# A change to a kernel

A Trainium2 kernel in Tile. Each change is traced through the code before it is run; then its result is given, and at the end why.

## The inputs

From the reference program:

~~~python
D_MODEL = 1024
BATCH = 1
SEQ = 256
DEPTH = 2
HEAD_DIM = 64
ROT_DIM = HEAD_DIM // 4
ROPE_THETA = 500000.0
QBLOCK = 128
EPS = 1e-6
MLA_HEADS = 8
MLA_Q_RANK = 256
MLA_KV_RANK = 128
MLA_NOPE = 64
MLA_ROPE = 32
MLA_V = 64
DIL_GROUPS = ((128, 1), (512, 4), (2048, 16))
DIL_HEADS = 4
DSA_HEADS = 8
IDX_HEADS = 8
IDX_DIM = 64
TOPK_MAX = 256
IN_SIZES = (MLA_Q_RANK, MLA_KV_RANK, MLA_ROPE,
            3 * DIL_HEADS * HEAD_DIM, 3 * DIL_HEADS * HEAD_DIM, 3 * DIL_HEADS * HEAD_DIM,
            DSA_HEADS * HEAD_DIM, HEAD_DIM, HEAD_DIM, IDX_HEADS * IDX_DIM, IDX_DIM, IDX_HEADS)
C_IN = sum(IN_SIZES)
N_BRANCH = 3
N_GROUPS = 4
EXPERTS_PER_GROUP = 8
N_EXPERTS = N_GROUPS * EXPERTS_PER_GROUP
TOP_K_SUB = 2
D_EXPERT = 256
kernel_name = "hybrid_mla_dilated_dsa_hmoe_deepnorm"
F32 = jnp.float32
_drawn_inputs = setup_inputs
def setup_inputs(seed: int = 0) -> dict:
    key = jax.random.key(seed)
    ks = jax.random.split(key, 24)
    L, D = DEPTH, D_MODEL
    beta = (8 * DEPTH) ** -0.25
    def nrm(k, shape, scale):
        return jax.random.normal(k, shape, F32) * scale
    return {
        "x": nrm(ks[0], (BATCH, SEQ, D), 1.0),
        "w_in": nrm(ks[1], (L, D, C_IN), D ** -0.5),
        "q_norm_g": 1.0 + nrm(ks[2], (L, MLA_Q_RANK), 0.01),
        "w_uq": nrm(ks[3], (L, MLA_Q_RANK, MLA_HEADS * (MLA_NOPE + MLA_ROPE)), MLA_Q_RANK ** -0.5),
        "kv_norm_g": 1.0 + nrm(ks[4], (L, MLA_KV_RANK), 0.01),
        "w_ukv": nrm(ks[5], (L, MLA_KV_RANK, MLA_HEADS * (MLA_NOPE + MLA_V)), MLA_KV_RANK ** -0.5),
        "w_gate": nrm(ks[6], (L, D, N_BRANCH * D), D ** -0.5),
        "b_gate": nrm(ks[7], (L, N_BRANCH * D), 0.01),
        "w_a": nrm(ks[8], (L, MLA_HEADS * MLA_V, D), beta * (MLA_HEADS * MLA_V) ** -0.5),
        "w_b": nrm(ks[9], (L, DIL_HEADS * HEAD_DIM, D), beta * (DIL_HEADS * HEAD_DIM) ** -0.5),
        "w_c": nrm(ks[10], (L, DSA_HEADS * HEAD_DIM, D), beta * (DSA_HEADS * HEAD_DIM) ** -0.5),
        "w_o": nrm(ks[11], (L, D, D), beta * D ** -0.5),
        "ln1_g": 1.0 + nrm(ks[12], (L, D), 0.01),
        "ln1_b": nrm(ks[13], (L, D), 0.01),
        "w_group": nrm(ks[14], (L, D, N_GROUPS), D ** -0.5),
        "b_group": nrm(ks[15], (L, N_GROUPS), 0.01),
        "w_sub": nrm(ks[16], (L, D, N_EXPERTS), D ** -0.5),
        "b_sub": nrm(ks[17], (L, N_EXPERTS), 0.01),
        "w1": nrm(ks[18], (L, N_EXPERTS, D, D_EXPERT), D ** -0.5),
        "w3": nrm(ks[19], (L, N_EXPERTS, D, D_EXPERT), D ** -0.5),
        "w2": nrm(ks[20], (L, N_EXPERTS, D_EXPERT, D), beta * D_EXPERT ** -0.5),
        "ln2_g": 1.0 + nrm(ks[21], (L, D), 0.01),
        "ln2_b": nrm(ks[22], (L, D), 0.01),
    }
def setup_inputs(seed=0):
    import zlib
    import numpy as np
    out = dict(_drawn_inputs(seed))
    spreads = {}
    factors = {'q_norm_g': 8.0,
     'kv_norm_g': 8.0,
     'b_gate': 8.0,
     'ln1_g': 3.029,
     'ln1_b': 2.994,
     'b_group': 7.02,
     'b_sub': 8.0,
     'ln2_g': 3.394,
     'ln2_b': 3.534}
    for name, (base, spread) in spreads.items():
        noise = np.random.default_rng([zlib.crc32(name.encode()), seed]).standard_normal(out[name].shape)
        drawn = base * np.exp(spread * noise) if base else spread * noise
        out[name] = jnp.asarray(drawn.astype(out[name].dtype))
    for name, factor in factors.items():
        out[name] = (out[name] * factor).astype(out[name].dtype)
    return out
~~~

## The kernel

This version passes the check below. Parts that the changes do not touch are left out, as marked.

~~~python
import math
from contextlib import ExitStack
import numpy as np
import concourse.bass as bass
import concourse.tile as tile
from concourse import mybir
from concourse._compat import with_exitstack
F32 = mybir.dt.float32
F32R = mybir.dt.float32r
BF = mybir.dt.bfloat16
I32 = mybir.dt.int32
AF = mybir.ActivationFunctionType
# ... lines 13 to 15 left out
P = 128
# ... lines 17 to 23 left out
ALPHA = float((2 * L) ** 0.25)
NEG = -1.0e30
# ... lines 26 to 31 left out
SEC = {"A": (0, 416), "B0": (416, 928), "V0": (928, 1184), "B1": (1184, 1696), "V1": (1696, 1952),
       "B2": (1952, 2464), "V2": (2464, 2720), "C1": (2720, 3232), "CK": (3232, 3360), "C2": (3360, 3872), "CI": (3872, 3944)}
CHUNKS = [("A", 0, 416),
          ("C", 3536, 408), ("C", 3128, 408), ("C", 2720, 408),
          ("B0", 416, 512), ("B0", 928, 256),
          ("B1", 1184, 512), ("B1", 1696, 256),
# ... lines 38 to 44 stand in the diff
         "s": 3.0, "n": 1.5, "t": 1.2, "m": 2.5}
CW = {}
MW = {}
def constants():
    cols, masks = [], []
    def put(name, a, cols=cols, where=CW):
        a = np.asarray(a, np.float32)
        where[name] = (sum(c.shape[1] for c in cols), a.shape[1])
        cols.append(a)
    def mask(name, a):
        put(name, a, masks, MW)
    i = np.arange(P)
    put("ident", np.eye(P))
    t = np.arange(T)
    def rope(rot):
        inv = (np.float32(THETA) ** (-(np.arange(0, rot, 2, dtype=np.float32) / np.float32(rot)))).astype(np.float32)
        ang = (t.astype(np.float32)[:, None] * inv[None, :]).astype(np.float32)
        c = np.cos(ang.astype(np.float64))
        s = np.sin(ang.astype(np.float64))
        cc = np.concatenate([c, c], 1).reshape(NT, P, rot)
        ss = np.concatenate([-s, s], 1).reshape(NT, P, rot)
        return cc.transpose(1, 0, 2).reshape(P, -1), ss.transpose(1, 0, 2).reshape(P, -1)
    cp, sp = rope(16)
    cm, sm = rope(32)
    put("cp", cp)
    put("sp", sp)
    put("cm", cm)
    put("sm", sm)
    put("ones", np.ones((P, P)))
    put("iota", np.broadcast_to(np.arange(CAP), (P, CAP)))
    put("iota32", np.broadcast_to(np.arange(NE), (P, NE)))
    put("revg", np.broadcast_to(4.0 - np.arange(4), (P, 4)))
    causal = i[:, None] >= i[None, :]
    put("noncausal", np.where(causal, 0.0, 1.0))
    mask("ident", np.eye(P))
    mask("tri", (i[:, None] < i[None, :]))
    mask("ones", np.ones((P, P)))
    mask("causal", np.where(np.concatenate([causal | True, causal], 1), 0.0, NEG))
    put("diag", np.where(causal, 0.0, NEG))
    for g, (w, d) in enumerate(((128, 1), (512, 4), (2048, 16))):
        same = (i[:, None] - i[None, :]) % d == 0
        off = same & ((P + i[:, None] - i[None, :]) <= w)
        mask(f"b{g}", np.where(np.concatenate([off, same & causal], 1), 0.0, NEG))
    return np.concatenate(cols, 1), np.concatenate(masks, 1)
CONSTS, MASKS = constants()
class Slots:
    def __init__(self, pool, n):
        self.pool, self.n, self.i = pool, n, 0
        self.live, self.log, self.changed = 0, [], None
# ... lines 94 to 99 left out
    def tile(self, shape, dt, name):
        self.i += 1
        return self.pool.tile(shape, dt, tag="slot", name=f"{name}_{self.i}", bufs=self.n)
# ... lines 103 to 118 left out
        self.slots, self.n, self.home, self.i = slots, n, home, i
# ... lines 120 to 125 left out
class Ring:
    def __init__(self, nc, slots, plan):
        self.nc, self.slots, self.plan = nc, slots, plan
        self.queue, self.tiles, self.ends = [], {}, {}
        self.hold = True
        slots.changed = self.pump
    def add(self, key, shape, src):
        self.queue.append((key, shape, src))
    def fits(self, key):
        held, ends = self.plan
        now, end = len(self.slots.log), ends[key]
        use = np.array(held[max(0, now - 1):end + 1]) + 1
# ... lines 138 to 147 left out
        self.tiles[key] = t
# ... lines 149 to 151 left out
    def get(self, key):
        while key not in self.tiles:
            assert not self.plan or self.fits(self.queue[0][0]), key
            self.issue()
        return self.tiles[key]
# ... lines 157 to 168 left out
class Trunk:
    def __init__(self, tc, ctx, a, out, dbg=None, plan=None):
        self.tc, self.nc, self.a, self.out, self.dbg = tc, tc.nc, a, out, dbg or {}
        nc = self.nc
        E = ctx.enter_context
        self.cpool = E(tc.tile_pool(name="cpool", bufs=1))
        self.sp = E(tc.tile_pool(name="sp", bufs=1))
        self.ps = E(tc.tile_pool(name="ps", bufs=1, space=PSUM))
        self.slots = Slots(E(tc.tile_pool(name="slots", bufs=NSLOT)), NSLOT)
# ... lines 178 to 183 left out
        return self.sp.tile(shape, dt, tag=tag, name=f"{tag}_{self.n}", bufs=bufs)
    def bank(self):
        self.n += 1
        return self.ps.tile([P, 512], F32, tag="bank", name=f"bank_{self.n}", bufs=8)
    def c(self, name, i=None, w=None):
        o, n = CW[name]
        v = self.cst[:, o:o + n]
        return v if i is None else v[:, i * w:(i + 1) * w]
# ... lines 192 to 214 left out
    def setup(self):
# ... lines 216 to 218 left out
        self.cst = self.cpool.tile([P, nconst], F32, name="cst")
# ... lines 220 to 222 left out
        self.ident = self.c("ident")
        one = self.cpool.tile([P, 3], F32, name="one")
        nc.vector.memset(one[:, 2:3], EPS / ALPHA ** 2)
        nc.vector.memset(one[:, 0:1], 1.0)
        nc.vector.memset(one[:, 1:2], EPS)
        self.one, self.eps, self.eps2 = one[:, 0:1], one[:, 1:2], one[:, 2:3]
        self.rp = self.cpool.tile([P, NT, 8], F32, name="rp")
        nc.vector.memset(self.rp, 3.0e38)
        for l in range(L):
            self.plan_weights(l)
        for c in range(2):
            for h in range(2):
                self.ring.get((0, "in", c, h))
        nc.sync.dma_start(self.cst[:, P:], a["consts"][:, P:])
        n = MASKS.shape[1]
        raw = self.slots.alloc([P, n], F32, "masks")
        nc.sync.dma_start(raw, a["masks"])
        self.mk = self.cpool.tile([P, n], BF, name="mk")
        m = {k: self.mk[:, o:o + w] for k, (o, w) in MW.items()}
        self.identb, self.trib, self.onesb, self.causal = m["ident"], m["tri"], m["ones"], m["causal"]
        self.bmask = [m[f"b{g}"] for g in range(3)]
        self.load_small(0)
        self.table(AF.Sqrt)
        for t in range(NT):
            self.make_xT(t)
        nc.gpsimd.tensor_copy(self.mk, raw)
        self.ring.hold = False
        self.slots.free(raw)
    def plan_weights(self, l):
# ... lines 252 to 266 left out
        for br, w, kt in ((0, "w_a", 4), (1, "w_b", 2), (2, "w_c", 4)):
            for half in range(2):
# ... lines 269 to 272 left out
                for q in range(2):
                    c0 = br * D + half * 512 + q * 256
                    r.add((l, "gate", br, half * 2 + q), [P, 8, 256], a["w_gate"][l, :, c0:c0 + 256].rearrange(kp, p=P))
# ... lines 276 to 291 left out
    def load_small(self, l):
# ... lines 293 to 303 left out
        self.wg = self.t([P, KD, 72], F32, "wg", 1)
        nc.gpsimd.dma_start(self.wg[:, :, 36:40], a["w_group"][l].rearrange("(k p) f -> p k f", p=P))
        nc.gpsimd.dma_start(self.wg[:, :, 40:72], a["w_sub"][l].rearrange("(k p) f -> p k f", p=P))
        self.br = self.t([1, 36], F32, "br", 1)
        nc.gpsimd.dma_start(self.br[:, 0:4], a["b_group"][l:l + 1])
        nc.gpsimd.dma_start(self.br[:, 4:36], a["b_sub"][l:l + 1])
    def small_T(self):
        nc = self.nc
        ps = self.bank()
        nc.tensor.transpose(ps[:, 0:P], self.v, self.ident)
# ... lines 314 to 317 left out
        w = self.wg[:, :, 36:72]
        for j in range(2):
            g = self.vec[:, 27 + 8 * j:35 + 8 * j, None].broadcast_to([P, KD, 36])
            nc.gpsimd.tensor_tensor(self.wg[:, :, 36 * j:36 * j + 36], w, g, op=ALU.mult)
    def small_rows(self):
        nc = self.nc
        ps = self.bank()
        for k in range(KD):
            nc.tensor.matmul(ps[:, 0:72], self.c("ones"), self.wg[:, k], start=k == 0, stop=False)
        nc.tensor.matmul(ps[:, 36:72], self.c("ones")[0:1], self.br, start=False, stop=True)
        self.wrow = self.t([P, 72], F32, "wrow", 1)
        nc.vector.tensor_copy(self.wrow, ps[:, 0:72])
    def load_gains(self, l, which, rows=P):
        gb = self.slots.alloc([P, 2, D], F32, "gb")
        for j, n in enumerate(("g", "b")):
            self.nc.gpsimd.dma_start(gb[:rows, j], self.a[f"ln{which}_{n}"][l:l + 1].broadcast_to([rows, D]))
        return gb
    def spread_gains(self, gb):
        for j in range(2):
            for h in range(2):
                ps = self.bank()
                row = gb[:, j, h * 512:(h + 1) * 512]
                self.nc.tensor.matmul(ps, self.c("ones")[0:1], row[0:1], start=True, stop=True)
                self.evac(row, ps, 512)
    def step(self, f, need=None, cost=0.45, key=None, after=()):
        self.q["steps"].append((f, need, cost, key, after))
    def ready(self, q):
        _, need, _, _, after = q["steps"][0]
        return (need is None or need in self.seen) and all(self.when.get(k, 1e9) + d <= self.pe for k, d in after)
    def pop(self, q):
        f, need, cost, key, _ = q["steps"].pop(0)
        assert need is None or need in self.seen, need
# ... lines 350 to 376 left out
    def make_xT(self, t):
# ... lines 378 to 382 left out
        for k in range(0, KD, 4):
            ps = self.bank()
            for j in range(4):
                nc.tensor.transpose(ps[:, j * P:(j + 1) * P], self.x[:, t, (k + j) * P:(k + j + 1) * P], self.ident)
# ... lines 387 to 394 left out
    def pieces(self, l):
        out = []
        def win(c):
# ... lines 398 to 401 left out
            for i in range(np_):
                h, kk = (i // 2, i % 2) if w > 256 else (0, i)
                def prep(h=h, kk=kk):
                    raw = self.ring.get((l, "in", c, h))
# ... lines 406 to 421 left out
        def uq():
            st = {}
            for i, (c0, w) in enumerate(((0, 512), (512, 256))):
                def prep(c0=c0, w=w):
                    raw = self.ring.get((l, "uq"))
# ... lines 427 to 435 left out
            def prep():
                raw = self.ring.get((l, "ukv"))
# ... lines 438 to 451 left out
        def gates(br, q):
            for j in range(2):
                ct = q * 2 + j
                def prep(j=j):
                    raw = self.ring.get((l, "gate", br, q))
                    return self.wsplit(raw[:, :, j * P:(j + 1) * P], 1024, (P, 8, P))
                def prod(sp, part, ct=ct, st=None):
# ... lines 459 to 465 left out
                    g = self.t([P, T], F32, "t1", T1)
                    b = br * 8 + ct
                    self.note("act", T)
                    self.nc.scalar.activation(g, ps[:, :T], AF.Tanh, bias=self.hbg[:, b:b + 1], scale=0.5)
                    self.g[br, ct] = g
                    if br == 2 and ct == 7:
                        self.slots.free(self.xTh, self.xTl)
                out.append((prep, prod, (l, "gate", br, q) if j else None, None))
        def outp(br, w, kt, i, need):
            cols = 1024 // kt
            ncol = cols // P
            def prep():
                if kt == 4:
                    raw = self.ring.get((l, w, i // 2))
                    return self.wsplit(raw[:, :, (i % 2) * cols:(i % 2 + 1) * cols], 1024, (P, 4, cols))
                raw = self.ring.get((l, w, 0))
                return self.wsplit(raw[:, :, i * cols:(i + 1) * cols], 1024, (P, 2, cols))
            def prod(sp, part):
                oh, ol = self.oT[br]
                for c in range(part * ncol // 2, (part + 1) * ncol // 2):
# ... lines 486 to 490 left out
                    self.merge(br, ct, ps[:, :T], self.g.pop((br, ct)))
                if part and i == 1024 // cols - 1:
                    if br == 0:
                        self.slots.free(self.oTs[0])
                    elif br == 1:
# ... lines 496 to 502 left out
        for br, w, kt, need in ((0, "w_a", 4, "oA"), (1, "w_b", 2, "oB"), (2, "w_c", 4, "oC")):
            if kt == 2:
                for half in range(2):
                    gates(br, half * 2)
                    gates(br, half * 2 + 1)
                    outp(br, w, kt, half, need)
                continue
            gates(br, 0)
            for q in range(4):
                if q < 3:
                    gates(br, q + 1)
                outp(br, w, kt, q, need)
        def mix(c):
            c0, w = WO[c]
            nk = 1024 // w
            for i in range(KD // nk):
                h, kk = (i // 2, i % 2) if w > 256 else (0, i)
                key = (l, "w_o", 0, h) if w > 256 else (l, "w_o", c)
                def prep(kk=kk, key=key):
                    raw = self.ring.get(key)
# ... lines 523 to 542 left out
    def merge(self, br, ct, ps, g):
# ... lines 544 to 546 left out
        if br == 0:
            nc.vector.scalar_tensor_tensor(m, g, 1.0, ps, op0=ALU.add, op1=ALU.mult)
            return
        tmp = self.t([P, T], F32, "t1", T1)
        nc.vector.scalar_tensor_tensor(tmp, g, 1.0, ps, op0=ALU.add, op1=ALU.mult)
        if br == 1:
# ... lines 553 to 560 left out
        nc.scalar.activation(hi, m, AF.Copy, scale=0.5)
        nc.vector.scalar_tensor_tensor(lo, m, 0.5, hi.bitcast(F32), op0=ALU.mult, op1=ALU.subtract)
    def rope(self, v, t, nh, half, c, s):
        nc = self.nc
        rot = 2 * half
        cc = self.c(c, t, rot)[:, None, :].broadcast_to([P, nh, rot])
        ss = self.c(s, t, rot)
        a = self.t([P, nh, rot], F32, "t1", T1)
        b = self.t([P, nh, rot], F32, "t1", T1)
        x = v[:, :, 0:rot]
        nc.gpsimd.tensor_tensor(a, x, cc, op=ALU.mult)
        nc.gpsimd.tensor_tensor(b[:, :, 0:half], x[:, :, half:rot], ss[:, None, 0:half].broadcast_to([P, nh, half]), op=ALU.mult)
        nc.gpsimd.tensor_tensor(b[:, :, half:rot], x[:, :, 0:half], ss[:, None, half:rot].broadcast_to([P, nh, half]), op=ALU.mult)
        nc.gpsimd.tensor_tensor(x, a, b, op=ALU.add)
        self.note("pool", 4 * nh * rot)
    def a_latents(self):
# ... lines 577 to 580 left out
        sq = self.t([P, 256], F32, "t1", T1)
        for t in range(NT):
            self.note("act", 256)
            self.note("act", 128)
            nc.scalar.activation(sq, pj[:, t, 0:256], AF.Square, scale=1.0 / 16.0, accum_out=ss[:, t:t + 1])
            nc.scalar.activation(sq[:, 0:128], pj[:, t, 256:384], AF.Square, scale=float(128 ** -0.5), accum_out=ss[:, 2 + t:3 + t])
# ... lines 587 to 596 left out
    def a_latT(self):
# ... lines 598 to 604 left out
        for grp in ((0, 1), (2,)):
            ps = self.bank()
            for j, k in enumerate(grp):
                for t in range(NT):
                    nc.tensor.transpose(ps[:, j * T + t * P:j * T + (t + 1) * P], pj[:, t, k * P:(k + 1) * P], self.ident)
            for j, k in enumerate(grp):
# ... lines 611 to 614 left out
                nc.scalar.activation(self.cTh[:, k], src, AF.Copy, scale=g)
# ... lines 616 to 622 left out
        for t in range(NT):
            nc.gpsimd.tensor_copy(self.kf[:, t, :, 64:96], pj[:, t, None, 384:416].broadcast_to([P, 8, 32]))
# ... lines 625 to 636 left out
    def a_T(self, which, t, hh):
# ... lines 638 to 640 left out
        ps = self.bank()
        for j in range(4):
            nc.tensor.transpose(ps[:96, j * P:(j + 1) * P], src[:, t, hh * 4 + j, :], self.ident)
        self.evac(dst[:, hh * 4:hh * 4 + 4, t * P:(t + 1) * P], ps[:96].rearrange("p (h t) -> p h t", h=4), 512)
    def scores(self, us):
        nc = self.nc
        blk, n = us[0]["blk"], len(us[0]["heads"])
        w = P * (blk + 1)
        ps = [self.bank() for _ in us]
        psv = [b[:, :n * w].rearrange("p (h k) -> p h k", h=n) for b in ps]
        for u, v in zip(us, psv):
            nc.tensor.matmul(v, self.identb, u["mask"](blk)[:, None, :].broadcast_to([P, n, w]), start=True, stop=False)
        for j in range(n):
            for u, b in zip(us, ps):
                q, k = u["qk"](u["heads"][j])
                nc.tensor.matmul(b[:, j * w:(j + 1) * w], q[:, blk * P:(blk + 1) * P], k[:, 0:w], start=False, stop=j == n - 1)
        for u, v in zip(us, psv):
            mx, sm = u["mx"], u["sm"]
            nc.vector.reduce_max(mx, v, axis=AX.X)
            nb = self.t([P, n], F32, f"nb{n}", 3)
            nc.vector.tensor_scalar(nb, mx, -u["scale"], None, op0=ALU.mult)
            self.note("dve", 512)
            if u.get("p") is None:
                u["pq"] = self.slots.part("p", 4)
                u["p"] = u["pq"].ap[:, :n * w].rearrange("p (h k) -> p h k", h=n)
            p = u["p"]
            for j in range(n):
                self.note("act", w)
                nc.scalar.activation(p[:, j], v[:, j], AF.Exp, bias=nb[:, j:j + 1], scale=u["scale"], accum_out=sm[:, j:j + 1])
    def normed(self, u):
        nc = self.nc
        blk, n = u["blk"], len(u["heads"])
# ... lines 673 to 679 left out
        nc.vector.tensor_tensor(p, p, u["r"][:, :, None].broadcast_to([P, n, w]), op=ALU.mult)
    def probT(self, us):
        nc = self.nc
        ps = self.bank()
# ... lines 684 to 686 left out
        for u in us:
            p = u["p"].rearrange("p h k -> p (h k)")
            u["pt"], u["pt0"], u["ptq"] = pt, n, ptq
            for j in range(len(u["heads"]) * (u["blk"] + 1)):
                nc.tensor.transpose(ps[:, n * P:(n + 1) * P], p[:, j * P:(j + 1) * P], self.ident)
                n += 1
        self.evac(pt, ps.rearrange("p (a t) -> p a t", a=4), 512)
        us[-1]["pq"].free()
    def pv(self, ps, us, first, last):
        nc = self.nc
        nkb = us[0]["blk"] + 1
        n = len(us[0]["heads"])
        for pr in range(n):
            for kb in range(nkb):
                for half, u in enumerate(us):
                    nc.tensor.matmul(ps[half * 64:(half + 1) * 64, pr * P:(pr + 1) * P], u["v"](u["heads"][pr], kb),
                                     u["pt"][:, u["pt0"] + pr * nkb + kb], start=first and pr == kb == 0,
                                     stop=last and pr == n - 1 and kb == nkb - 1)
        for q in {id(u["ptq"]): u["ptq"] for u in us}.values():
            q.free()
    def put_o(self, ps, u, oT):
        blk, n, p0 = u["blk"], len(u["heads"]), u["heads"][0] // 2
        oh, ol = (o[:, p0:p0 + n, blk * P:(blk + 1) * P] for o in oT)
        self.split(oh, ol, ps[:, :n * P].rearrange("p (a t) -> p a t", a=n), n * P)
    def pv_pair(self, us, oT):
        ps = self.bank()
        self.pv(ps, us, True, True)
        self.put_o(ps, us[0], oT)
    def unit(self, blk, heads, **kw):
        u = dict(blk=blk, heads=heads)
        u.update(kw)
        return u
    def units_pipe(self, mk, oT, done, free, needs, first, joint):
        us = [mk(0, [0, 2, 4, 6]), mk(0, [1, 3, 5, 7]), mk(1, [0, 2]), mk(1, [1, 3]), mk(1, [4, 6]), mk(1, [5, 7])]
        def sc(i):
            def f(us):
                for u in us:
                    nh = len(u["heads"])
                    u["mx"] = self.t([P, nh], F32, f"mx{nh}", 4)
                    u["sm"] = self.t([P, nh], F32, f"sm{nh}", 4)
                self.scores(us)
            pr = us[2 * i:2 * i + 2]
            if joint:
                self.step(lambda: f(pr), needs.get(i), cost=2.1, key=(done, "s", i), after=first.get(i, ()))
            else:
                for j in range(2):
                    self.step(lambda j=j: f(pr[j:j + 1]), needs.get(i), cost=1.05, key=(done, "s", i), after=first.get(i, ()))
        def nm(i):
            self.step(lambda: [self.normed(u) for u in us[2 * i:2 * i + 2]], cost=0.0, key=(done, "n", i), after=[((done, "s", i), DELAY["s"])])
        def tr(i):
            for j in range(2):
                self.step(lambda j=j: self.probT([us[2 * i + j]]), key=(done, "t", i), after=[((done, "n", i), DELAY["n"])])
        def pv(i):
            self.step(lambda: self.pv_pair(us[2 * i:2 * i + 2], oT()), after=[((done, "t", i), DELAY["t"])])
        sc(0)
        sc(1)
# ... lines 743 to 746 left out
        sc(2)
# ... lines 748 to 758 left out
    def plan_A(self):
        self.step(self.a_latents, ("in", 0), cost=0.05, key="lat")
        self.step(self.a_latT, None, cost=0.7, after=[("lat", DELAY["lat"])])
        self.step(self.a_ropeq, "kv", cost=0.05, key="ropeq")
        for which in (1, 0):
            for t in range(NT):
                for hh in range(2):
                    self.step(lambda w=which, t=t, hh=hh: self.a_T(w, t, hh), key="aT", after=[("ropeq", 0.0 if which else DELAY["rope"])])
        self.step(lambda: self.slots.free(self.qnt, self.kft), cost=0.0)
        def mk(blk, heads):
            return self.unit(blk, heads, scale=float(96 ** -0.5), mask=lambda b: self.causal[:, P * (1 - b):],
                             qk=lambda h: (self.qTA[:, h], self.kTA[:, h]),
                             v=lambda h, kb: self.vA[:, kb, h, :])
        self.units_pipe(mk, lambda: self.oT[0], "oA", lambda: (self.slots.free(self.qTA, self.kTA), self.vAt.free()), {},
                        {0: [("aT", DELAY["t"])]}, False)
    def c_prep_idx(self, t):
        nc = self.nc
        c2, ci = self.pj["C2"], self.pj["CI"]
        if t == 0:
            self.iqh, self.cqh = self.slots.half("iqT"), self.slots.half("cqT")
            self.iqT, self.cqT = (h.ap.rearrange("p (a t) -> p a t", a=4) for h in (self.iqh, self.cqh))
            self.ikT, self.ckT = (self.t([P, T], F32, "t1", T1) for _ in range(2))
        self.rope(c2[:, t, 0:512].rearrange("p (h d) -> p h d", h=8), t, 8, 8, "cp", "sp")
        self.rope(ci[:, t, None, 0:64], t, 1, 8, "cp", "sp")
        nc.gpsimd.tensor_copy(self.dup[:, t, 0:2], ci[:, t, None, 0:64].broadcast_to([P, 2, 64]))
        nc.vector.tensor_scalar(self.iw[:, t], ci[:, t, 64:72], float(8 ** -0.5 * 64 ** -0.5), None, op0=ALU.mult)
    def c_prep_q(self, t):
# ... lines 786 to 789 left out
        nc.gpsimd.tensor_copy(self.dup[:, t, 2:4], ck[:, t, None, 0:64].broadcast_to([P, 2, 64]))
        nc.gpsimd.tensor_copy(self.dup[:, t, 4], ck[:, t, 64:128])
    def c_T(self, which, t):
# ... lines 793 to 795 left out
        ps = self.bank()
        for j in range(4):
            nc.tensor.transpose(ps[:, j * P:(j + 1) * P], src[:, t, j * P:(j + 1) * P], self.ident)
        self.evac(dst[:, 0:4, t * P:(t + 1) * P], ps.rearrange("p (h t) -> p h t", h=4), 512)
    def c_Tk(self, which):
        nc = self.nc
        dst = (self.ikT, self.ckT)[which]
        ps = self.bank()
        for t in range(NT):
            nc.tensor.transpose(ps[:, t * P:(t + 1) * P], self.dup[:, t, 2 * which:2 * which + 2].rearrange("p a d -> p (a d)"), self.ident)
        self.evac(dst, ps[:, :T], T)
    def c_index(self, blk, pair):
        nc = self.nc
        n, w = len(pair[0]), P * (blk + 1)
        ps = [self.bank() for _ in pair]
        for j in range(n):
            for heads, b in zip(pair, ps):
                h = heads[j]
                r = slice((h % 2) * 64, (h % 2) * 64 + 64)
                nc.tensor.matmul(b[:, j * w:(j + 1) * w], self.iqT[r, h // 2, blk * P:(blk + 1) * P], self.ikT[r, 0:w], start=True, stop=True)
        sc = self.sc[:, blk, 0:w]
        for heads, b in zip(pair, ps):
# ... lines 818 to 821 left out
            for j, h in enumerate(heads):
                self.note("dve", w)
                if h == 0:
                    nc.vector.tensor_scalar(sc, rl[:, j], self.iw[:, blk, h:h + 1], 0.0, op0=ALU.mult, op1=ALU.add)
                else:
                    nc.vector.scalar_tensor_tensor(sc, rl[:, j], self.iw[:, blk, h:h + 1], sc, op0=ALU.mult, op1=ALU.add)
            q.free()
    def c_topk(self, blk, i):
        nc = self.nc
        w = P * (blk + 1)
        sc = self.sc[:, blk, 0:w]
        if i == 0:
            nc.vector.tensor_tensor(sc[:, w - P:w], sc[:, w - P:w], self.c("diag"), op=ALU.add)
        m8 = self.t([P, 8], F32, "m8", 2)
        nc.vector.max(m8, sc)
        nc.vector.match_replace(sc, m8, sc, -3.0e38)
        self.note("dve", w)
        self.note("dve", w)
    def c_mask(self, blk):
        nc = self.nc
        w = P * (blk + 1)
        sc = self.sc[:, blk, 0:w]
        if blk:
            nc.vector.tensor_scalar(self.selm[:, 1, 0:P], sc[:, 0:P], -2.0e38, NEG, op0=ALU.is_ge, op1=ALU.mult)
        d = sc[:, w - P:w]
        nc.vector.scalar_tensor_tensor(d, d, -2.0e38, self.c("noncausal"), op0=ALU.is_ge, op1=ALU.max)
        nc.vector.tensor_scalar(self.selm[:, blk, w - P:w], d, NEG, None, op0=ALU.mult)
    def plan_C(self):
        def init():
            self.c_prep_idx(0)
            self.c_prep_idx(1)
        self.q = self.queues["I"]
        self.step(init, ("in", 2), cost=0.05, key="ci")
        self.step(lambda: self.c_Tk(0), after=[("ci", DELAY["ci"])])
        for t in range(NT):
            self.step(lambda t=t: self.c_T(0, t), key="cT")
        for i, (blk, pair) in enumerate(((0, ([0, 2, 4, 6], [1, 3, 5, 7])), (1, ([0, 2], [1, 3])), (1, ([4, 6], [5, 7])))):
# ... lines 859 to 879 left out
        for blk in range(2):
# ... lines 881 to 888 left out
        def mk(blk, heads):
# ... lines 890 to 892 left out
            return self.unit(blk, heads, scale=0.125, mask=lambda b: self.selm[:, b, 0:P * (b + 1)], qk=qk,
# ... lines 894 to 898 left out
    def b_T(self, g, t):
# ... lines 900 to 903 left out
        ps = self.bank()
        for j in range(4):
            nc.tensor.transpose(ps[:, j * P:(j + 1) * P], self.pj[f"B{g}"][:, t, j * P:(j + 1) * P], self.ident)
# ... lines 907 to 909 left out
    def b_merge(self):
# ... lines 911 to 915 left out
        nc.vector.tensor_tensor(mx, mx, m[:, None, :].broadcast_to([P, 3, 8]), op=ALU.subtract)
        nc.scalar.activation(mx, mx, AF.Exp, scale=0.125)
# ... lines 918 to 921 left out
        nc.vector.tensor_tensor(mx, mx, m[:, None, :].broadcast_to([P, 3, 8]), op=ALU.mult)
    def plan_B(self):
# ... lines 924 to 928 left out
        U = {}
        for g in range(3):
            for i, (blk, heads, c0) in enumerate(((0, [0, 2], 0), (0, [1, 3], 2), (1, [0, 2], 4), (1, [1, 3], 6))):
                U[g, i] = self.unit(blk, heads, scale=0.125, qk=qk(g), col=(g, c0),
                                    mask=(lambda b, g=g: self.bmask[g][:, 128:256] if b == 0 else self.bmask[g]),
                                    v=(lambda h, kb, g=g: self.vB[:, g, kb, h * 64:(h + 1) * 64]))
        def sc(g, i):
# ... lines 936 to 939 left out
            for k in (i, i + 1):
                u = U[g, k]
                c0, n = u["col"][1], len(u["heads"])
# ... lines 943 to 949 left out
        for g in range(3):
# ... lines 951 to 953 left out
            self.step(rp, ("in", 4 + 2 * g), cost=0.05, key=("br", g))
            for t in range(NT):
                self.step(lambda g=g, t=t: self.b_T(g, t), key=("bT", g), after=[(("br", g), DELAY["br"])])
            for i in (0, 2):
                self.step(lambda g=g, i=i: sc(g, i), cost=2.1 if i else 1.28, key="bs", after=[(("bT", g), DELAY["t"])])
# ... lines 959 to 964 left out
        def nm(g, i):
            u = U[g, i]
            c0, n = u["col"][1], len(u["heads"])
            u["r"] = self.mxB[:, g, c0:c0 + n]
            self.normed(u)
        def out(i, g):
            if g == 0:
                self.oB = self.bank()
            us = [U[g, i], U[g, i + 1]]
            self.pv(self.oB, us, g == 0, g == 2)
            if g == 2:
                self.put_o(self.oB, us[0], self.oT[1])
# ... lines 977 to 980 left out
        def tr(j):
            i, g = seq[j]
            for us in ([U[g, i], U[g, i + 1]],) if i == 0 else ([U[g, i]], [U[g, i + 1]]):
                self.step(lambda us=us: self.probT(us), key=("bt", j), after=[(("nm", j), DELAY["n"])])
# ... lines 985 to 1000 left out
    def begin_mixer(self, l):
# ... lines 1002 to 1015 left out
        ps = self.pieces(l)
# ... lines 1017 to 1027 left out
        def prep(i):
            if i >= nfill or i in ahead:
                return
            for n in need_alloc.get(chunk_of.get(i), ()):
# ... lines 1032 to 1041 left out
                elif n == "CI":
# ... lines 1043 to 1047 left out
                    self.sc, self.iw = cut(1040, 256), cut(1552, 8)
# ... lines 1049 to 1064 left out
    def mixer(self, l, late=None):
        nc = self.nc
        prep, do = self.prep, self.do
        ps, nfill, n_wo = self.marks
# ... lines 1069 to 1079 left out
        for i in range(4, nfill - 4):
# ... lines 1081 to 1093 left out
            if i == n_wo - 1:
                assert not any(q["steps"] for q in self.queues.values())
                self.slots.free(self.oTs[2], self.merged)
                self.table(AF.Sqrt)
# ... lines 1098 to 1128 left out
        self.table(AF.Exp)
    def table(self, func):
        d = self.t([P, 1], F32, "dummy", 1)
        self.nc.scalar.activation(d, self.one, func)
# ... lines 1133 to 1144 left out
    def ln1_T(self, t, c):
        nc = self.nc
        c0, w = WO[c]
        ps = self.bank()
        for j in range(0, w, P):
            nc.tensor.transpose(ps[:, j:j + P], self.x[:, t, c0 + j:c0 + j + P], self.ident)
        sT = self.t([P, w], F32, "t1" if w == 256 else "t2", T1 if w == 256 else T2)
# ... lines 1152 to 1165 left out
    def ln1_logits(self, t, c):
# ... lines 1167 to 1170 left out
        ps = self.raw[t]
        for k in range(WO[c][0] // P, sum(WO[c]) // P):
            nc.tensor.matmul(ps[:, 0:36], self.sT[t][k], self.wg[:, k, 0:36], start=k == 0, stop=k == KD - 1)
# ... lines 1174 to 1178 left out
    def ln1_xn(self, t):
# ... lines 1180 to 1183 left out
        nc.scalar.activation(self.xn[:, t], self.x[:, t].rearrange("p (q k) -> p k q", k=KD), AF.Identity, bias=nmr, scale=mv[:, 2:3])
    def spread_row(self, j):
        ps = self.bank()
        for k in range(4):
            self.nc.tensor.matmul(ps[:, k * P:(k + 1) * P], self.ident[:, j + k:j + k + 1].broadcast_to([P, P]), self.v,
                                  start=True, stop=True)
        return ps
    def ln1_out(self, t, h):
        x = self.t([P, 512], F32, "t2", T2)
# ... lines 1193 to 1198 left out
    def residual(self, xs, h):
        for t in range(NT):
            self.acc[t][h] = self.bank()
            self.nc.tensor.matmul(self.acc[t][h], self.ident, xs[t], start=True, stop=False)
# ... lines 1203 to 1218 left out
    def ln2_xn(self, t, acc):
# ... lines 1220 to 1222 left out
        nc.scalar.activation(self.x[:, t, 512:1024], acc[1], AF.Identity, bias=mv[:, 3:4], scale=mv[:, 2:3])
    def next_T(self, t):
# ... lines 1225 to 1229 left out
        for k in range(KD):
            j = k // 4 * 2 + k % 2
            nc.tensor.transpose(self.xps[k // 2 % 2][:, j * P:(j + 1) * P], self.x[:, t, k * P:(k + 1) * P], self.ident)
    def next_xT(self, t, h):
        nc = self.nc
        ts = slice(t * P, (t + 1) * P)
        y = [self.t([P, 2, P], F32, "t1", T1) for _ in range(2)]
        for i in range(2):
            for j in range(2):
                k = 4 * h + 2 * j + i
                src, g, b = self.xps[j][:, (2 * h + i) * P:(2 * h + i + 1) * P], self.vec[:, 43 + k:44 + k], self.vec[:, 51 + k:52 + k]
                if j:
                    nc.scalar.activation(y[j][:, i], src, AF.Identity, bias=b, scale=g)
# ... lines 1243 to 1255 left out
    def select(self, lg, rep, Mb, sub, m8, mg):
# ... lines 1257 to 1260 left out
        for f in (lambda t: v.reduce_max(mg[t], lg[t][:, 0:4], axis=AX.X),
                  lambda t: v.scalar_tensor_tensor(first[t], lg[t][:, 0:4], mg[t], self.c("revg"), op0=ALU.is_ge, op1=ALU.mult),
                  lambda t: v.reduce_max(mf[t], first[t], axis=AX.X),
                  lambda t: v.tensor_scalar(first[t], first[t], mf[t], NEG, op0=ALU.is_lt, op1=ALU.mult),
                  lambda t: v.tensor_tensor(sub[t].rearrange("p (g e) -> p g e", g=4), lg[t][:, 4:36].rearrange("p (g e) -> p g e", g=4),
                                            first[t][:, :, None].broadcast_to([P, 4, 8]), op=ALU.add),
                  lambda t: v.max(m8[t], sub[t]),
                  lambda t: v.tensor_copy(self.rp[:, t, 0:2], m8[t][:, 0:2]),
                  lambda t: v.match_replace(rep[t], self.rp[:, t], sub[t], -3.0e38),
                  lambda t: v.tensor_scalar(Mb[t], rep[t], -2.0e38, None, op0=ALU.is_lt)):
            for t in range(NT):
                f(t)
    def route(self, l):
# ... lines 1274 to 1276 left out
        Mb = self.t([P, NT, NE], BF, "Mb", 1)
# ... lines 1278 to 1283 left out
        ps = self.bank()
# ... lines 1285 to 1288 left out
        z = self.t([P, NT, 6], F32, "z", 1)
        zs = self.t([P, 2, NT], F32, "zs", 1)
        nc.gpsimd.tensor_scalar(ng, mg, -1.0, None, op0=ALU.mult)
        nc.gpsimd.tensor_scalar(n1, m8[:, :, 0], -1.0, None, op0=ALU.mult)
        for t in range(NT):
# ... lines 1294 to 1300 stand in the diff
        nc.tensor.matmul(ps[:, 64:96], self.onesb, Mb[:, 0], start=True, stop=False)
        nc.tensor.matmul(ps[:, 64:96], self.onesb, Mb[:, 1], start=False, stop=True)
        self.gain1.append(self.spread_row(39))
        nc.vector.tensor_scalar(off, rp, -2.0e38, 1000.0, op0=ALU.is_ge, op1=ALU.mult)
        nc.vector.tensor_tensor(self.rank, ps[:, 0:64].rearrange("p (t e) -> p t e", t=2), off, op=ALU.add)
# ... lines 1306 to 1316 left out
    def dispatch(self, e0):
        nc = self.nc
        pm = self.t([P, NT, 2 * Q, CAP], F32, "t2", T2)
        io = self.c("iota")[:, None, :].broadcast_to([P, 2 * Q, CAP])
        for t in range(NT):
            rk = self.rank[:, t, e0:e0 + 2 * Q, None].broadcast_to([P, 2 * Q, CAP])
            nc.vector.tensor_tensor(pm[:, t], io, rk, op=ALU.is_equal)
        return pm
    def weighted(self, e0, pm):
        nc = self.nc
        wm = self.t([P, NT, 2 * Q, CAP], F32, "t2", T2)
        for t in range(NT):
            cb = self.comb[:, t, e0:e0 + 2 * Q, None].broadcast_to([P, 2 * Q, CAP])
            nc.gpsimd.tensor_tensor(wm[:, t], pm[:, t], cb, op=ALU.mult)
        self.wm[e0] = wm
    def gather_k(self, pm, j, xg, k):
        nc = self.nc
        ps = self.bank()
# ... lines 1335 to 1338 left out
        for i in range(2):
            g, b = self.gpk[:, k + i:k + i + 1], self.gpk[:, KD + k + i:KD + k + i + 1]
            nc.scalar.activation(xg[:, k + i], ps[:, i * P:(i + 1) * P], AF.Identity, bias=b, scale=g)
    def slots_T(self, e):
# ... lines 1343 to 1345 left out
        ps = self.bank()
        for t in range(NT):
            nc.tensor.transpose(ps[:, t * P:(t + 1) * P], wm[:, t, j:j + Q].rearrange("p e c -> p (e c)"), self.ident)
        cw = self.t([P, 1], F32, "cw", 3)
        junk = self.t([P, T], F32, "t1", T1)
        pt = self.t([P, T], F32R, "t1", T1)
# ... lines 1352 to 1356 left out
    def moe(self, l):
        nc = self.nc
        self.wm = {}
        xgs = self.slots.alloc([P, 2, KD, P], F32, "xg")
        def gather(e, pm, ks):
            for k in ks:
                self.gather_k(pm, e % (2 * Q), xgs[:, e // Q % 2], k)
        pm = self.disp
# ... lines 1365 to 1370 stand in the diff
        for e in range(0, NE, Q):
            e0 = e // (2 * Q) * (2 * Q)
            xg = xgs[:, e // Q % 2]
            hp = self.bank()
            for c, n in ((0, "w1"), (1, "w3")):
                w = [self.ring.get((l, n, e + i)) for i in range(Q)]
# ... lines 1377 to 1386 left out
            si = self.t([P, DE], F32, "t1", T1)
            nc.scalar.activation(si, hp[:, 0:256], AF.Silu)
            h = self.t([P, 2, P], F32, "t1", T1)
# ... lines 1390 to 1393 left out
            if e == NE - Q:
                self.table(AF.Sqrt)
# ... lines 1396 to 1403 left out
            for j in range(2):
                nc.tensor.transpose(tp[:, j * P:(j + 1) * P], h[:, j], self.ident)
            hT = self.t([P, 2, P], F32, "t1", T1)
# ... lines 1407 to 1420 left out
            for c in range(2):
                if last:
                    w2 = [self.ring.get((l, "w2", e + i // 2 * 2, c))[:, i % 2] for i in range(Q)]
                else:
                    w2 = [self.ring.get((l, "w2", e + i))[:, :, c * 512:(c + 1) * 512] for i in range(Q)]
# ... lines 1426 to 1503 left out
    def slow_path(self, l, n, cnt, acc, wb, x1T):
        nc, tc, a = self.nc, self.tc, self.a
        with tc.If(n > CAP):
            for t in range(NT):
                for k in range(0, KD, 4):
                    ps = self.bank()
                    for j in range(4):
                        nc.tensor.transpose(ps[:, j * P:(j + 1) * P], self.xn[:, t, k + j], self.ident)
# ... lines 1512 to 1515 left out
            nc.vector.tensor_scalar(over, self.rank, float(CAP), None, op0=ALU.is_ge)
# ... lines 1517 to 1519 left out
            hs = self.t([P, NT, DE], F32, "t2", T2)
            hT = self.t([P, 2, P], F32, "t1", T1)
            cw = self.t([P, NT], F32, "ovc", 1)
            oh = self.t([P, NE], F32, "ovo", 1)
            with tc.For_i(0, NE, 1) as e:
# ... lines 1525 to 1527 left out
                with tc.If(m > CAP):
# ... lines 1529 to 1532 left out
                    for n_ in ("w1", "w3"):
                        w = wb.rearrange("p (k f) -> p k f", k=KD)
                        nc.sync.dma_start(w, a[n_][l, bass.ds(e, 1)].rearrange("o (p k) f -> p (o k) f", p=P))
                        for t in range(NT):
# ... lines 1537 to 1539 left out
                            if n_ == "w1":
                                nc.scalar.activation(hs[:, t], ps[:, 0:DE], AF.Silu)
# ... lines 1542 to 1545 left out
                    for t in range(NT):
                        tp = self.bank()
                        for j in range(2):
                            nc.tensor.transpose(tp[:, j * P:(j + 1) * P], hs[:, t, j * P:(j + 1) * P], self.ident)
# ... lines 1550 to 1587 left out
~~~

## The check

Each version is built for the chip and then run in the instruction-level simulator with its race detector on. The run must end, and the outputs must be finite and agree with the reference within bounds. A version can fail by a data race, a semaphore race, a deadlock, NaN or inf, wrong values, a read of memory that it has not written, or a refusal by the build. The simulator fills memory that was never written with NaN and refuses most reads of bytes that still belong to an earlier tile. Tile gives a tile its slot at its first write; tiles of one tag take their slots in the order in which the code first writes them, while other ready work may be reordered; a deadlock over slots is found when the kernel is built.

## Change 1, to the kernel above

~~~diff
--- before.py
+++ after.py
@@ -38,7 +38,7 @@
           ("B2", 1952, 512), ("B2", 2464, 256)]
 WO = [(0, 512), (512, 256), (768, 256)]
 NSLOT = 22
-T1, T2 = 9, 4
+T1, T2 = 4, 4
 LA = 3
 DUE = {"A": 29, "I": 31, "K": 52, "C": 63, "B": 50}
 DELAY = {"lat": 9.0, "rope": 4.0, "ci": 6.5, "cq": 6.5, "k": 1.0, "index": 2.0, "sel": 1.0, "br": 3.5, "bs": 3.0,
@@ -1294,7 +1294,6 @@
             nc.scalar.activation(z[:, t, 0:4], lgs[t][:, 0:4], AF.Exp, bias=ng[:, t:t + 1], accum_out=zs[:, 0, t:t + 1])
             nc.scalar.activation(z[:, t, 4:6], m8[:, t, 0:2], AF.Exp, bias=n1[:, t:t + 1], accum_out=zs[:, 1, t:t + 1])
             nc.scalar.activation(es[:, t], sub[:, t], AF.Exp, bias=n1[:, t:t + 1])
-        self.table(AF.Silu)
         nc.tensor.matmul(ps[:, 0:32], self.trib, Mb[:, 0], start=True, stop=True)
         nc.tensor.matmul(ps[:, 32:64], self.onesb, Mb[:, 0], start=True, stop=False)
         nc.tensor.matmul(ps[:, 32:64], self.trib, Mb[:, 1], start=False, stop=True)
@@ -1365,6 +1364,7 @@
         self.weighted(0, pm)
         gather(0, pm, range(0, KD, 2))
         nxt = self.slots_T(0)
+        self.table(AF.Silu)
         rows = [[self.ln1_out(t, h) for t in range(NT)] for h in range(2)]
         acc = self.acc = [[None, None] for _ in range(NT)]
         comb = None
~~~

### Trace

1. The diff, hunk by hunk.
 - `T1, T2 = 9, 4` becomes `T1, T2 = 4, 4`: every `self.t(..., "t1", T1)` in pool `sp` now shares 4 slots instead of 9. Shapes and indices do not change.
 - `self.table(AF.Silu)` leaves `route`. It touches the [P, 1] tile of tag `dummy` and the ScalarE table state.
 - The same call enters `moe` after `nxt = self.slots_T(0)`.

2. The table move. `table` runs `self.nc.scalar.activation(d, self.one, func)`, reading `self.one`, which `setup` writes by `nc.vector.memset(one[:, 0:1], 1.0)`. Who reads `d`? No printed line does, so the call only brings a table set forward. The Trainium skill's ScalarE page says that a load is placed before every activation that needs one, so position alone cannot give `nc.scalar.activation(si, hp[:, 0:256], AF.Silu)` a wrong table. The new place still precedes the loop `for e in range(0, NE, Q)`. Its operands are legal SBUF ones. The effect is on timing.

3. Neighbours of the added call: `self.slots_T(0)` before it and `self.ln1_out(t, h)` after it, with `d` in tag `dummy`, one buffer. Could one buffer block? Each earlier dummy has a single writer and no reader, so its slot comes free when that activation ends. The removed call carried no wait that other printed code relied on.

4. Space: five fewer `t1` slots only shrinks `sp`; no sum is needed.

5. Now tag `t1`. The question is whether any code keeps four such tiles alive and needs the first write of a fifth in order to release one. One holder is in `gates`: `g = self.t([P, T], F32, "t1", T1)`, written by the `AF.Tanh` activation and stored by `self.g[br, ct] = g`. The printed reader is `merge`, reached through `self.g.pop((br, ct))`.

6. Branch 0 by hand. `gates(0, 0)` makes ct 0 and 1; at q = 0 `gates(0, 1)` makes ct 2 and 3, so four are alive. Then `outp` with q = 0 has cols = 256, ncol = 2: part 0 merges ct 0, part 1 merges ct 1. For `br == 0` `merge` does `nc.vector.scalar_tensor_tensor(m, g, 1.0, ps, ...)` and returns, taking no `t1` tile of its own. With nothing else held, this branch fits exactly in 4. `ikT` and `ckT` of `c_prep_idx` use the tag as well, and may be alive here, but their interleaving rests on scheduling lines that are left out.

7. Branch 1. kt = 2, so the order is `gates(br, half * 2)`, `gates(br, half * 2 + 1)`, `outp(br, w, kt, half, need)`. At half = 0 the gates write ct 0, 1, 2, 3: four slots, all full. `outp` has cols = 512, ncol = 4; part 0 begins with ct 0. `merge` now goes past the early return:
 `tmp = self.t([P, T], F32, "t1", T1)`
 `nc.vector.scalar_tensor_tensor(tmp, g, 1.0, ps, op0=ALU.add, op1=ALU.mult)`.
 The write of `tmp` is the fifth. Which slot could it get? ct 1, 2 and 3 wait for later merges, and ct 0 is read by this very instruction. Its slot is released after the instruction, yet the instruction cannot start before it has a slot.

8. Could reordering free something? First writes of one tag follow code order, so `tmp` comes after the four tanh writes; and ct 1's reader is its own `merge`, whose `tmp` is first written later still. A `t1` tile from another queue can only take slots, not add any. With 9 slots there were five over, which covers this.

9. Other branches. Branch 2 does the same at its first `outp`: ct 0 to 3 alive, then `tmp`. The last q is milder: at q = 3 only ct 6 and 7 remain, so `tmp` fits. Half = 1 of branch 1 repeats the fault with ct 4 to 7. `rope` needs `a` and `b` together, on top of whatever gates are held; in isolation two fit.

10. Weighing. The table move is benign. The `t1` cycle in `merge` of branch 1 holds on every schedule, because the instruction needs a fifth slot while its own operand holds one of four. Another block over the same tag could come sooner in layer 0, but it would be of the same class. Slot deadlocks appear at build time, before any value or race could show. The forecast is a deadlock.

Verdict before the run: it deadlocks (chance of passing: 2 in 100).

### Result

The version deadlocked.

~~~text
DeadlockException: Deadlock detected!
Tile t1_179_1585 (needed by I-1587, InstTensorTensor from kernel.py::572) is waiting for a slot of tag 't1' of pool 'sp' (bufs=4); all of that tag's slots are held by t1_163_1469, t1_172_1530, t1_174_1560, t1_178_1584.
If the tiles on a line above must be live at the same time, raise bufs= for their tag or give some of them another tag.
  line 1584, in kernel: with tile.TileContext(nc) as tc:
~~~

## Why change 1 failed

Another version passed the same check. Against the failing version (the hunks that bear on the fault; 8 others are left out):

~~~diff
--- before.py
+++ after.py
@@ -37,8 +37,8 @@
           ("B1", 1184, 512), ("B1", 1696, 256),
           ("B2", 1952, 512), ("B2", 2464, 256)]
 WO = [(0, 512), (512, 256), (768, 256)]
-NSLOT = 22
-T1, T2 = 4, 4
+NSLOT = 23
+T1, T2 = 5, 3
 LA = 3
 DUE = {"A": 29, "I": 31, "K": 52, "C": 63, "B": 50}
 DELAY = {"lat": 9.0, "rope": 4.0, "ci": 6.5, "cq": 6.5, "k": 1.0, "index": 2.0, "sel": 1.0, "br": 3.5, "bs": 3.0,
~~~

The message reports a slot cycle on tag `t1`, at `rope`. The blocked InstTensorTensor, at kernel.py::572, is by line count the write of `b[:, :, 0:half]`, the second scratch tile of a `rope` call.

`rope` takes `a` and `b`, both tag `t1`. The only printed release of `a` is after `nc.gpsimd.tensor_tensor(x, a, b, op=ALU.add)`, which also needs `b`. So a call needs two slots at once. The diff cut T1 from 9 to 4. The four holders are t1_163_1469, t1_172_1530, t1_174_1560 and t1_178_1584. By its adjacent number the last is likely this call's own `a`, with t1_179_1585 as `b`. The other three are older tiles, likely gate `g` tiles of `gates` that wait for `merge`; their owners are not printed. Three held plus two is five against four. The rule, with the condition in the message's hint: it deadlocks when all slots of the tag are held while a further tile needs one, and these tiles must be live at the same time.

The repair line is `T1, T2 = 5, 3`: a fifth slot lets `b` be written, so the add can run and release both. It cures this shortage by capacity. `NSLOT = 23` and T2 going to 3 do not supply the slot. In the passing kernel the nine slots protected the same lines. The moved `self.table(AF.Silu)` plays no part.

On a chip. The build stops while the instructions are being ordered, so no program exists and nothing reaches a chip.

The trace in hindsight. The forecast was right, but by another site than the one reported: the trace put the cycle in `merge` of branch 1, while the message stops at a `rope` tile. Steps 5 and 10 blamed the right tag and the cut to 4. Step 9 came nearest: `rope` needs "`a` and `b` together, on top of whatever gates are held", but went no further. Step 6 rested on scheduling left out, and step 10 allowed an earlier block on the tag, which happened. The `merge` shortage of steps 7 and 8, four gate tiles plus `tmp` for four slots, was not run, since the build stopped before it; the passing version has five slots, which fits that count.

To carry over. When a tag's slot count is cut, list for every helper that holds two tiles of the tag at once, such as `rope`, which older tiles of that tag may still be held when it runs, and not only the longest holders.
